# A change to a kernel

A Trainium2 kernel in Tile. Each change is traced through the code before it is run; then its result is given, and at the end why.

## The inputs

From the reference program:

~~~python
D_MODEL = 1024
BATCH = 1
SEQ = 2048
DEPTH = 1
HEAD_DIM = 64
MIX_WIDTH = D_MODEL
FOX_HEADS = (MIX_WIDTH // 2) // HEAD_DIM
SWA_Q_HEADS = (MIX_WIDTH // 2) // HEAD_DIM
SWA_KV_HEADS = 2
SWA_GROUP = SWA_Q_HEADS // SWA_KV_HEADS
WINDOW = 128
Q_BLOCK = 128
ROPE_THETA = 10000.0
RMS_EPS = 1e-6
FOX_W = FOX_HEADS * HEAD_DIM
SWA_W = SWA_Q_HEADS * HEAD_DIM
SWA_KV_W = SWA_KV_HEADS * HEAD_DIM
IN_SIZES = (FOX_W, FOX_W, FOX_W, FOX_HEADS, FOX_W, SWA_W, SWA_KV_W, SWA_KV_W, SWA_W)
IN_WIDTH = FOX_W * 4 + FOX_HEADS + SWA_W * 2 + SWA_KV_W * 2
kernel_name = "hybrid_fox_swa_sink_parallel_heads"
_drawn_inputs = setup_inputs
def setup_inputs(seed: int = 0) -> dict:
    key = jax.random.key(seed)
    ks = jax.random.split(key, 12)
    x = jax.random.normal(ks[0], (BATCH, SEQ, D_MODEL), jnp.float32)
    c = jax.random.normal(ks[1], (BATCH, D_MODEL), jnp.float32)
    positions = jnp.broadcast_to(jnp.arange(SEQ, dtype=jnp.int32)[None, :], (BATCH, SEQ))
    w_ada = jax.random.normal(ks[2], (DEPTH, D_MODEL, 3 * D_MODEL), jnp.float32) * (0.5 * D_MODEL ** -0.5)
    b_ada = jax.random.normal(ks[3], (DEPTH, 3 * D_MODEL), jnp.float32) * 0.02
    g_pre = 1.0 + 0.1 * jax.random.normal(ks[4], (DEPTH, D_MODEL), jnp.float32)
    w_in = jax.random.normal(ks[5], (DEPTH, D_MODEL, IN_WIDTH), jnp.float32) * D_MODEL ** -0.5
    b_fgate = jax.random.uniform(ks[6], (DEPTH, FOX_HEADS), jnp.float32, 1.0, 4.0)
    sinks = jax.random.normal(ks[7], (DEPTH, SWA_Q_HEADS), jnp.float32)
    w_out = jax.random.normal(ks[8], (DEPTH, MIX_WIDTH, D_MODEL), jnp.float32) * MIX_WIDTH ** -0.5
    g_post = 1.0 + 0.1 * jax.random.normal(ks[9], (DEPTH, D_MODEL), jnp.float32)
    return {"x": x, "c": c, "positions": positions, "w_ada": w_ada, "b_ada": b_ada,
            "g_pre": g_pre, "w_in": w_in, "b_fgate": b_fgate, "sinks": sinks,
            "w_out": w_out, "g_post": g_post}
def setup_inputs(seed=0):
    import zlib
    import numpy as np
    out = dict(_drawn_inputs(seed))
    spreads = {}
    factors = {'sinks': 8.0}
    for name, (base, spread) in spreads.items():
        noise = np.random.default_rng([zlib.crc32(name.encode()), seed]).standard_normal(out[name].shape)
        drawn = base * np.exp(spread * noise) if base else spread * noise
        out[name] = __import__('jax').numpy.asarray(drawn.astype(out[name].dtype))
    for name, factor in factors.items():
        out[name] = (out[name] * factor).astype(out[name].dtype)
    return out
~~~

## The kernel

This version passes the check below. Parts that the changes do not touch are left out, as marked.

~~~python
import math
from contextlib import ExitStack
import concourse.bass as bass
import concourse.tile as tile
from concourse import mybir
from concourse.bass_isa import ReduceOp
from concourse.masks import make_identity
from concourse._compat import with_exitstack
F32 = mybir.dt.float32
F32R = mybir.dt.float32r
F16 = mybir.dt.float16
BF16 = mybir.dt.bfloat16
# ... lines 13 to 16 left out
P = 128
S = 2048
D = 1024
KT = D // P
NB = S // P
CH = 512
NCH = S // CH
HALF = 1024
EPS = 1e-6
PS_SCALE = 2.0 ** -25
NEG = -1.0e30
W_AHEAD = 400
EVAC_AHEAD = 1000
ROPE_AHEAD = 300
LIFT = 10.0 * math.log(2.0)
LIFT_A = 3.0 * math.log(2.0)
XA, XB, XC = 2.0 ** 15, 2.0 ** 6, 2.0 ** -5
XM, XR, VW = 66, 69, 129
TWO_PI = 2.0 * math.pi
OFF_QA, OFF_KA, OFF_VA, OFF_FA, OFF_ZA = 0, 512, 1024, 1536, 1544
OFF_QB, OFF_KB, OFF_VB, OFF_ZB = 2056, 2568, 2696, 2824
# ... lines 38 to 54 left out
):
    nc = tc.nc
    V, A, G, PE, SP = nc.vector, nc.scalar, nc.gpsimd, nc.tensor, nc.sync
# ... lines 58 to 60 left out
    PSUM = bass.MemoryType.PSUM
    dram = ctx.enter_context(tc.tile_pool(name="dram", bufs=1, space=DRAM))
    ph1 = ExitStack()
    ps_mm = ph1.enter_context(tc.tile_pool(name="ps_mm", bufs=2, space=PSUM, reuse_waits="tile"))
    ps_s = ph1.enter_context(tc.tile_pool(name="ps_s", bufs=2, space=PSUM, reuse_waits="tile"))
    ps_pv = ph1.enter_context(tc.tile_pool(name="ps_pv", bufs=2, space=PSUM, reuse_waits="tile"))
    const = ctx.enter_context(tc.tile_pool(name="const", bufs=1))
    small = ctx.enter_context(tc.tile_pool(name="small", bufs=4))
    o_d = [dram.tile([CH, D], F32, name=f"o_d{t}") for t in range(NCH)]
    z_d = dram.tile([KT, P, S], F32, name="z_d")
    gg_d = dram.tile([P, D], F32, name="gg_d")
    def sm(n, tag):
        return small.tile([P, n], F32, tag=tag, name=tag)
# ... lines 74 to 77 left out
    def rsqrt_mean(dst, ss, n):
# ... lines 79 to 84 left out
        for it in range(3):
            t = sm(n, "rs_t")
            V.tensor_tensor(t[:], y[:], y[:], op=ALU.mult)
            V.tensor_tensor(t[:], t[:], v[:], op=ALU.mult)
            V.tensor_scalar(t[:], t[:], -0.5, 1.5, op0=ALU.mult, op1=ALU.add)
            y2 = dst if it == 2 else sm(n, "rs_y")
            V.tensor_tensor(y2[:], y[:], t[:], op=ALU.mult)
            y = y2
# ... lines 93 to 100 stand in the diff
    pH = const.tile([P, 1], F32, name="pH")
    Gp = const.tile([P, KT], F32, name="Gp")
    Shp = const.tile([P, KT], F32, name="Shp")
    def load_w(pieces, name, width=P, dst=None, floor=None):
        raw = wpool.tile([P, KT, width], F32, tag=f"wraw{width}", name=f"wr_{name}")
        o = 0
        for col0, n in pieces:
            SP.dma_start(raw[:, :, o:o + n], w_in0[:, col0:col0 + n].rearrange("(k p) n -> p k n", p=P))
            o += n
        with tc.high_priority(offset=W_AHEAD):
# ... lines 111 to 114 left out
            pw = sm(1, "w_pw")
            pow2_floor(pw[:], mx2[:], "w_p2")
            if floor is not None:
                V.tensor_tensor(pw[:], pw[:], floor[:], op=ALU.max)
            sw = sm(1, "w_sw")
            V.reciprocal(sw[:], pw[:])
# ... lines 121 to 127 stand in the diff
    def kappa(pw, name):
        kap = const.tile([P, 1], F32, name=f"kap_{name}")
        V.tensor_scalar(kap[:], pw[:], pH[:], 0.125, op0=ALU.mult, op1=ALU.mult)
        return kap
    ident = const.tile([P, P], F32, name="ident")
    identb = const.tile([P, P], BF16, name="identb")
    identh = const.tile([P, P], F16, name="identh")
    dmaskT = const.tile([P, P], BF16, name="dmaskT")
    lift = const.tile([P, 1], F32, name="lift")
    pfl = const.tile([P, 1], F32, name="pfl")
    csum = const.tile([P, 8, NB], F32, name="csum")
    dmask = const.tile([P, P], BF16, name="dmask")
    bmask = const.tile([P, 2 * P], F32, name="bmask")
    bfg = const.tile([P, 8], F32, name="bfg")
    snk = const.tile([P, 8], F32, name="snk")
    with tc.tile_pool(name="start", bufs=1) as st, tc.tile_pool(name="xin", bufs=7) as xin, \
            tc.tile_pool(name="hst", bufs=3) as hst, tc.tile_pool(name="wad", bufs=2) as wad:
# ... lines 145 to 161 left out
        pt = ps_mm.tile([P, CH], F32, tag="mm", name="pt")
# ... lines 163 to 179 left out
        pm = ps_mm.tile([P, CH], F32, tag="mm", name="pm")
# ... lines 181 to 203 left out
        early = {}
        for ci in range(NCH):
# ... lines 206 to 246 left out
        with tc.high_priority(offset=ROPE_AHEAD):
# ... lines 248 to 301 left out
            pg = ps_mm.tile([P, CH], F32, tag="mm", name="pg")
# ... lines 303 to 318 left out
        pf = ps_mm.tile([P, NB, 2, 8], F32, tag="mm", name="pf")
# ... lines 320 to 337 left out
        pc = ps_mm.tile([P, CH], F32, tag="mm", name="pc")
        PE.matmul(pc[:, 0:P], triu[:], lsf, start=True, stop=True)
        PE.matmul(pc[:, P:2 * P], ones[:], lsf, start=True, stop=True)
        cm = st.tile([P, 2, NB, 8], F32, name="cm")
        V.tensor_copy(cm[:].rearrange("p a t h -> p (a t h)"), pc[:, 0:2 * P])
        tot = st.tile([P, 8], F32, name="tot")
        V.memset(tot[:], 0.0)
# ... lines 345 to 511 stand in the diff
        n = next(n for n in order_ if n not in held)
        order_.remove(n)
        order_.append(n)
# ... lines 515 to 571 stand in the diff
        for col0, n in pieces:
            SP.dma_start(raw[:, :, o:o + n], w_in0[:, col0:col0 + n].rearrange("(k p) n -> p k n", p=P))
            o += n
        wq[key] = [raw]
    def w_max(key):
        mx = sm(1, "w_mx")
        V.tensor_reduce(mx[:], wq[key][0][:], axis=AX.XY, op=ALU.max, apply_absolute_value=True)
# ... lines 579 to 585 stand in the diff
        if floor:
            V.tensor_tensor(pw[:], pw[:], pfl[:], op=ALU.max)
# ... lines 588 to 614 stand in the diff
            if k == 0:
                st_[0] = bank(True)
            whl, ps = wq[key], bk[st_[0]][:]
            for n, (a, b) in enumerate(((0, 0), (0, 1), (1, 0))):
# ... lines 619 to 633 stand in the diff
                SP.dma_start(T[0:64, 2:4, cols_], stg[64:128, :, :])
                SP.dma_start(T[64:128, 1, cols_], stg[0:64, 1, :])
# ... lines 636 to 654 stand in the diff
                cv2 = sm(NB, "a_cv")
                V.scalar_tensor_tensor(cv2[:], lk[:, :, col], -x_, cv[:], op0=ALU.mult, op1=ALU.add)
                cv = cv2
    def key_rows(hd, c_):
        ext_rows(lk[:, 4 * c_:4 * c_ + 4, :], Ts[hd % 2][64:XR, 2, c_ * CH:(c_ + 1) * CH])
    mxt = {}
    def max_units(hd, ci):
        T = Ts[hd % 2]
# ... lines 663 to 689 left out
        us = [lambda u=u, pc=pc: seg(u, pc) for u in range(4) for pc in range(ci + 1)]
        us[-1] = lambda f=us[-1]: (f(), rows())
        return us, ext
    class Step:
        def __init__(self, hd, ci, blocks, first, last):
            self.hd, self.ci, self.first, self.last = hd, ci, first, last
            self.blocks, o = [], 0
            for b in blocks:
                u0 = max(0, b - 4 * ci)
                self.blocks.append((b, u0, o))
                o += CH - u0 * P
            self.w = o
        def scores(self):
            T, ci = Ts[self.hd % 2], self.ci
            self.st = ps_st.tile([P, 2 * CH], F32, tag="st", name="sta")
            for b, u0, o in self.blocks:
                w = CH - u0 * P
                kb_ = slice(b * P, (b + 1) * P)
                qc = slice(ci * CH + u0 * P, (ci + 1) * CH)
                diag = b >= 4 * ci
                PE.matmul(self.st[:, o:o + w], T[:, 3, kb_], T[:, 1, qc], start=True, stop=False)
                PE.matmul(self.st[:, o:o + w], T[0:XR, 2, kb_], T[0:XR, 0, qc], start=False, stop=not diag)
                if diag:
# ... lines 713 to 722 stand in the diff
            hd, ph = self.hd, self.ph
            if self.first:
                self.po_[0] = ps_po.tile([P, 4, 65], F32, tag="po", name="poa")
            po = self.po_[0]
            for n, (b, u0, o) in enumerate(self.blocks):
                for u in range(u0, 4):
                    pq = slice(o + (u - u0) * P, o + (u - u0 + 1) * P)
                    PE.matmul(po[:, u, :], ph[:, 0, pq], vt[:, b, hd, 0:65],
                              start=(self.first and n == 0 and u == 0), stop=False)
                    PE.matmul(po[:, u, 0:64], ph[:, 0, pq], vt[:, b, hd, 65:VW], start=False, stop=False)
                    PE.matmul(po[:, u, :], ph[:, 1, pq], vt[:, b, hd, 0:65], start=False,
                              stop=(self.last and n == len(self.blocks) - 1))
# ... lines 735 to 741 stand in the diff
        po_ = {}
    steps = []
    for hd in range(8):
        for ci in range(NCH):
# ... lines 746 to 764 stand in the diff
            us, ext2 = max_units(hd, ci)
# ... lines 766 to 848 stand in the diff
                steps[s + 1].scores()
            stp_.exp32()
            tick()
            if s:
                steps[s - 1].low()
            for u in todo[:half]:
# ... lines 855 to 874 stand in the diff
        return ctx.enter_context(tc.tile_pool(name=name, bufs=bufs, side=side, reuse_waits="tile"))
    wo = out_pool("wo", 1, "right")
    wor = out_pool("wor", 2, "right")
    oin = out_pool("oin", 2, "left")
# ... lines 879 to 887 left out
    for t in range(NB):
        rows_ = slice(t * P, (t + 1) * P)
# ... lines 890 to 903 left out
        ss = sm(2, "y_ss")
        for n in range(2):
            py = ps_mm.tile([P, CH], F32, tag="mm", name="py")
# ... lines 907 to 921 left out
def kernel(**inputs):
# ... lines 923 to 929 left out
    for name in _INS:
        a = _np.ascontiguousarray(inputs[name])
        arrays[f"in_{name}_dram"] = a
        args.append(nc.dram_tensor(f"in_{name}_dram", a.shape, _mybir.dt.from_np(a.dtype), kind="ExternalInput").ap())
    freq = _np.array([[10000.0 ** (-(j % 32) / 32.0)] for j in range(P)], _np.float32)
    arrays["in_freq_dram"] = freq
    args.append(nc.dram_tensor("in_freq_dram", freq.shape, _mybir.dt.from_np(freq.dtype), kind="ExternalInput").ap())
# ... lines 937 to 943 left out
~~~

## The check

Each version is built for the chip and then run in the instruction-level simulator with its race detector on. The run must end, and the outputs must be finite and agree with the reference within bounds. A version can fail by a data race, a semaphore race, a deadlock, NaN or inf, wrong values, a read of memory that it has not written, or a refusal by the build. The simulator fills memory that was never written with NaN and refuses most reads of bytes that still belong to an earlier tile. Tile gives a tile its slot at its first write; tiles of one tag take their slots in the order in which the code first writes them, while other ready work may be reordered; a deadlock over slots is found when the kernel is built.

## Change 1, to the kernel above

~~~diff
--- before.py
+++ after.py
@@ -93,8 +93,9 @@
     right = ExitStack()
     hpool = right.enter_context(tc.tile_pool(name="hpool", bufs=1, side="right"))
     wpool = right.enter_context(tc.tile_pool(name="wpool", bufs=2, side="right"))
+    wpq = right.enter_context(tc.tile_pool(name="wpq", bufs=1, side="right"))
     swx = ExitStack()
-    swc = swx.enter_context(tc.tile_pool(name="swc", bufs=1, side="right"))
+    swc = swx.enter_context(tc.tile_pool(name="swc", bufs=1))
     hT = [hpool.tile([P, 2, KT, CH], F16, name=f"hT{i}") for i in range(NCH)]
     cosT = swc.tile([P, S], F32, name="cosT")
     sinT = swc.tile([P, S], F32, name="sinT")
@@ -121,7 +122,7 @@
             V.tensor_scalar(sw[:], sw[:], 2.0 ** 14, None, op0=ALU.mult)
             whl = dst
             if dst is None:
-                whl = wpool.tile([P, 2, KT, width], F16, tag=f"whl{width}", name=f"wh_{name}")
+                whl = (wpq if name == "kb" else wpool).tile([P, 2, KT, width], F16, tag=f"whl{width}", name=f"wh_{name}")
             A.activation(whl[:, 0], raw[:], AF.Identity, scale=sw[:])
             V.scalar_tensor_tensor(whl[:, 1], raw[:], sw[:], whl[:, 0], op0=ALU.mult, op1=ALU.subtract)
         return whl, pw
@@ -345,167 +346,10 @@
         for t in range(NB):
             V.tensor_tensor(csum[:, :, t], cm[:, 0, t, :], tot[:], op=ALU.add)
             V.tensor_tensor(tot[:], tot[:], cm[:, 1, t, :], op=ALU.add)
-    att = ExitStack()
-    swa = ExitStack()
-    def att_pool(name, bufs, stack=att):
-        return stack.enter_context(tc.tile_pool(name=name, bufs=bufs, reuse_waits="tile"))
-    op_ = att_pool("op", 2)
-    stp = att_pool("stp", 3)
-    abp = att_pool("abp", 4, swa)
-    kp = att_pool("kp", 5, swa)
-    vp = att_pool("vp", 3, swa)
-    php = att_pool("php", 4, swa)
-    ptp = att_pool("ptp", 3, swa)
-    def project(whl, evac):
-        for ci in range(NCH):
-            ps = ps_mm.tile([P, CH], F32, tag="mm", name="psmm")
-            for k in range(KT):
-                for n, (a, b) in enumerate(((0, 0), (0, 1), (1, 0))):
-                    PE.matmul(ps[:], whl[:, a, k, :], hT[ci][:, b, k, :],
-                              start=(k == 0 and n == 0), stop=(k == KT - 1 and n == 2))
-            with tc.high_priority(offset=EVAC_AHEAD):
-                evac(ci, ps)
-    def split_psum(ps, hi, lo):
-        A.activation(hi, ps, AF.Copy, scale=PS_SCALE)
-        V.scalar_tensor_tensor(lo, ps, PS_SCALE, hi, op0=ALU.mult, op1=ALU.subtract)
-    def stack_q(stg, dst, r0, o):
-        c_ = slice(o, o + CH)
-        SP.dma_start(dst[0:64, :, c_], stg[r0:r0 + 64, :, :])
-        SP.dma_start(dst[64:128, 0, c_], stg[r0:r0 + 64, 1, :])
-        SP.dma_start(dst[64:128, 1, c_], stg[r0:r0 + 64, 0, :])
-    def stack_k(stg, dst, r0, o):
-        SP.dma_start(dst[0:64, o:o + CH], stg[r0:r0 + 64, 0, :])
-        SP.dma_start(dst[64:128, o:o + CH], stg[r0:r0 + 64, 1, :])
-    def project_v(col0, name):
-        whl, pw = early.pop("vb") if name == "vb" else load_w([(col0, P)], name)
-        kap = kappa(pw, name)
-        tiles = []
-        def evac(ci, ps):
-            stg = stp.tile([P, 2, CH], F16, tag="st", name="stv")
-            split_psum(ps[:], stg[:, 0, :], stg[:, 1, :])
-            if ci % 2 == 0:
-                tiles.append(vp.tile([P, 2, 2, 4, P], F16, tag="v", name="vt"))
-            SP.dma_start_transpose(tiles[-1][:, ci % 2].rearrange("p a b c -> p (a b) c"),
-                                   stg[:].rearrange("p a n -> p (a n)"))
-        project(whl, evac)
-        return tiles, kap
-    def v_block(tiles, kb, hl):
-        return tiles[kb // 8][:, (kb // 4) % 2, hl, kb % 4, :]
-    def project_z(col0, kt, name):
-        whl, pw = load_w([(col0, P)], name)
-        cz = const.tile([P, 1], F32, name=f"cz_{name}")
-        V.tensor_scalar(cz[:], pw[:], pH[:], 2.0 ** -29, op0=ALU.mult, op1=ALU.mult)
-        def evac(ci, ps):
-            t = op_.tile([P, CH], F32, tag="tz", name="tz")
-            A.activation(t[:], ps[:], AF.Tanh, scale=cz[:])
-            V.scalar_tensor_tensor(t[:], t[:], 1.0, ps[:], op0=ALU.add, op1=ALU.mult)
-            SP.dma_start(z_d[kt, :, ci * CH:(ci + 1) * CH], t[:])
-        project(whl, evac)
-        return cz
-    with tc.tile_pool(name="swt", bufs=2, reuse_waits="tile") as swt, \
-            tc.tile_pool(name="sws", bufs=4, reuse_waits="tile") as sws:
-        def rope_evac(ci, ps, stg):
-            cols_ = slice(ci * CH, (ci + 1) * CH)
-            qf = swt.tile([P, CH], F32, tag="qf", name="qf")
-            A.activation(qf[:], ps[:], AF.Copy, scale=PS_SCALE)
-            qs = swt.tile([P, CH], F32, tag="qs", name="qs")
-            for r in range(4):
-                SP.dma_start(qs[32 * r:32 * r + 32, :], qf[32 * (r ^ 1):32 * (r ^ 1) + 32, :])
-            V.tensor_tensor(qf[:], qf[:], cosT[:, cols_], op=ALU.mult)
-            G.tensor_tensor(qs[:], qs[:], sinT[:, cols_], op=ALU.mult)
-            V.tensor_tensor(qf[:], qf[:], qs[:], op=ALU.add)
-            A.activation(stg[:, 0, :], qf[:], AF.Copy)
-            V.tensor_tensor(stg[:, 1, :], qf[:], stg[:, 0, :], op=ALU.subtract)
-        wk, pwk = early.pop("kb")
-        kap_k = kappa(pwk, "kb")
-        kst = [[kp.tile([P, HALF], F16, tag="k", name=f"kb{g}") for g in range(2)] for _ in range(2)]
-        def evac_kb(ci, ps):
-            stg = stp.tile([P, 2, CH], F16, tag="st", name="stk")
-            rope_evac(ci, ps, stg)
-            for g in range(2):
-                stack_k(stg, kst[ci // 2][g], 64 * g, (ci % 2) * CH)
-        project(wk, evac_kb)
-        vtl, kap_v = project_v(OFF_VB, "vb")
-        for j in range(4):
-            g = j // 2
-            wq, pwq = load_w([(OFF_QB + j * P, P)], f"qb{j}")
-            ab = {}
-            def evac_qb(ci, ps):
-                stg = stp.tile([P, 2, CH], F16, tag="st", name="stq")
-                rope_evac(ci, ps, stg)
-                for h in range(2):
-                    if ci % 2 == 0:
-                        ab[h, ci // 2] = abp.tile([P, 2, HALF], F16, tag="ab", name="ab")
-                    stack_q(stg, ab[h, ci // 2], 64 * h, (ci % 2) * CH)
-            project(wq, evac_qb)
-            kap_q = kappa(pwq, f"qb{j}")
-            cz = project_z(OFF_ZB + j * P, 4 + j, f"zb{j}")
-            scl = const.tile([P, 1], F32, name=f"scl_b{j}")
-            V.tensor_scalar(scl[:], kap_q[:], kap_k[:], 0.125, op0=ALU.mult, op1=ALU.mult)
-            fac = const.tile([P, 1], F32, name=f"fac_b{j}")
-            V.tensor_tensor(fac[:], kap_v[:], cz[:], op=ALU.mult)
-            for i in range(NB):
-                k0 = max(i - 1, 0)
-                w = (i + 1 - k0) * P
-                nk = w // P
-                moff = 2 * P - w
-                pss = ps_s.tile([P, 2, 2 * P], F32, tag="s", name="pss")
-                sm_ = sws.tile([P, 2, 2 * P], F32, tag="ss", name="sm_")
-                m = sm(2, "b_m")
-                for h in range(2):
-                    q = ab[h, i // 8]
-                    qo = (i % 8) * P
-                    spans = [(k0, i + 1)] if (k0 // 8 == i // 8) else [(k0, i), (i, i + 1)]
-                    for a_, b_ in spans:
-                        kk = kst[a_ // 8][g][:, (a_ % 8) * P:(a_ % 8) * P + (b_ - a_) * P]
-                        for n in range(2):
-                            PE.matmul(pss[:, h, (a_ - k0) * P:(b_ - k0) * P], q[:, n, qo:qo + P], kk,
-                                      start=(n == 0), stop=(n == 1))
-                    V.tensor_tensor_reduce(sm_[:, h, :w], pss[:, h, :w], bmask[:, moff:], scale=1.0, scalar=-3.0e38,
-                                           op0=ALU.add, op1=ALU.max, accum_out=m[:, h:h + 1])
-                snk2 = snk[:, 2 * j:2 * j + 2]
-                ms = sm(2, "b_ms")
-                V.scalar_tensor_tensor(ms[:], m[:], scl[:], snk2, op0=ALU.mult, op1=ALU.max)
-                nb_ = sm(2, "b_nb")
-                V.tensor_scalar(nb_[:], ms[:], -1.0, LIFT, op0=ALU.mult, op1=ALU.add)
-                es = sm(2, "b_es")
-                V.tensor_tensor(es[:], snk2, nb_[:], op=ALU.add)
-                A.activation(es[:], es[:], AF.Exp)
-                ph = php.tile([P, 2 * HALF], F16, tag="ph", name="phb")
-                rs = sm(2, "b_rs")
-                for h in range(2):
-                    A.activation(ph[:, h * w:(h + 1) * w], sm_[:, h, :w], AF.Exp, scale=scl[:], bias=nb_[:, h:h + 1])
-                    A.activation(sm_[:, h, :w], sm_[:, h, :w], AF.Exp, scale=scl[:], bias=nb_[:, h:h + 1],
-                                 accum_out=rs[:, h:h + 1])
-                V.tensor_tensor(ph[:, 2 * w:4 * w].rearrange("p (h k) -> p h k", h=2), sm_[:, :, :w],
-                                ph[:, 0:2 * w].rearrange("p (h k) -> p h k", h=2), op=ALU.subtract)
-                V.tensor_tensor(rs[:], rs[:], es[:], op=ALU.add)
-                rinv = sm(2, "b_ri")
-                V.reciprocal(rinv[:], rs[:])
-                ptt = ptp.tile([P, 16, P], F16, tag="pt", name="ptb")
-                SP.dma_start_transpose(ptt[:, :4 * nk, :], ph[:, :4 * w])
-                po = ps_pv.tile([P, 2, 64], F32, tag="pv", name="pob")
-                for h in range(2):
-                    for b in range(nk):
-                        for n, (pp_, vv) in enumerate(((0, 0), (0, 1), (1, 0))):
-                            PE.matmul(po[:, h, :], ptt[:, (pp_ * 2 + h) * nk + b, :],
-                                      v_block(vtl, k0 + b, vv)[:, 64 * g:64 * g + 64],
-                                      start=(b == 0 and n == 0), stop=(b == nk - 1 and n == 2))
-                on = op_.tile([P, P], F32, tag="on", name="on")
-                for h in range(2):
-                    V.tensor_scalar(on[:, h * 64:(h + 1) * 64], po[:, h, :], rinv[:, h:h + 1], fac[:],
-                                    op0=ALU.mult, op1=ALU.mult)
-                SP.dma_start(o_d[i // 4][(i % 4) * P:(i % 4 + 1) * P, (4 + j) * P:(5 + j) * P], on[:])
-    swx.close()
-    swa.close()
     ph1.close()
-    fox = ExitStack()
-    def fox_pool(name, bufs, **kw):
-        return fox.enter_context(tc.tile_pool(name=name, bufs=bufs, reuse_waits="tile", **kw))
-    ps_bk = fox_pool("ps_bk", 1, space=PSUM)
-    ps_st = fox_pool("ps_st", 2, space=PSUM)
-    ps_po = fox_pool("ps_po", 1, space=PSUM)
-    fxv = fox_pool("fxv", 1, side="right")
+    bkx = ExitStack()
+    ps_bk = bkx.enter_context(tc.tile_pool(name="ps_bk", bufs=1, space=PSUM, reuse_waits="tile"))
+    fxv = right.enter_context(tc.tile_pool(name="fxv", bufs=1, side="right"))
     bk = [ps_bk.tile([P, CH], F32, name=f"bk{n}") for n in range(3)]
     held, order_ = set(), [0, 1, 2]
     def bank(hold=False):
@@ -515,57 +359,20 @@
         if hold:
             held.add(n)
         return n
+    def release(n):
+        held.discard(n)
+        order_.remove(n)
+        order_.append(n)
     late = []
     def after(n, f):
         late.append([n, f])
     def tick():
-        now = [e for e in late if e[0] <= 1]
+        now = [f for n, f in late if n <= 1]
         late[:] = [[n - 1, f] for n, f in late if n > 1]
-        for _, f in now:
+        for f in now:
             f()
-    vt = fxv.tile([P, NB, 8, VW], F16, name="vt")
-    V.memset(vt[:, :, :, 64:65], 1.0)
-    kap_v = []
-    vx = ExitStack()
-    fxw = vx.enter_context(tc.tile_pool(name="fxw", bufs=1, reuse_waits="tile"))
-    whv = fxw.tile([P, 2, KT, 512], F16, name="whv")
-    def value_units(t):
-        st_ = {}
-        def unit(k):
-            if k == 0:
-                st_[0] = bank(True)
-            ci, o = t // 4, (t % 4) * P
-            for n, (a, b) in enumerate(((0, 0), (1, 0), (0, 1))):
-                PE.matmul(bk[st_[0]][:], hT[ci][:, a, k, o:o + P], whv[:, b, k, :],
-                          start=(k == 0 and n == 0), stop=(k == KT - 1 and n == 2))
-            if k == KT - 1:
-                pv8 = bk[st_[0]][:].rearrange("p (h d) -> p h d", h=8)
-                after(1, lambda: A.activation(vt[:, t, :, 0:64], pv8, AF.Copy, scale=PS_SCALE))
-                def lo():
-                    V.scalar_tensor_tensor(vt[:, t, :, 65:VW], pv8, PS_SCALE, vt[:, t, :, 0:64],
-                                           op0=ALU.mult, op1=ALU.subtract)
-                    held.discard(st_[0])
-                after(2, lo)
-        return [lambda k=k: unit(k) for k in range(KT)]
-    lk = fxv.tile([P, NB, XR], F16, name="lk")
-    V.memset(lk[:], 0.0)
-    V.memset(lk[:, :, 66:67], XA)
-    V.memset(lk[:, :, 67:68], XB)
-    lq = [fxv.tile([P, 4, XR], F16, name=f"lq{n}") for n in range(2)]
-    for n in range(2):
-        V.memset(lq[n][:], 0.0)
-        V.memset(lq[n][:, :, 64:65], XA)
-        V.memset(lq[n][:, :, 65:66], XB)
-        V.memset(lq[n][:, :, 68:69], XC)
-    def ext_rows(src, dst):
-        px = bk[bank()][:]
-        for u in range(4):
-            PE.matmul(px[0:XR, u * P:(u + 1) * P], src[:, u, :], identh[:], start=True, stop=True)
-        after(1, lambda: A.activation(dst, px[64:XR, :], AF.Copy))
-    fxq = fox_pool("fxq", 1, side="right")
-    fxz = fox_pool("fxz", 2, side="right")
-    Ts = [fxq.tile([P, 4, S], F16, name=f"T{n}") for n in range(2)]
     wq = {}
+    floors = {}
     def w_load(key, pieces):
         raw = wpool.tile([P, KT, P], F32, tag="wraw128", name=f"wr_{key}")
         o = 0
@@ -579,7 +386,7 @@
         mx2 = sm(1, "w_mx2")
         G.partition_all_reduce(mx2[:], mx[:], channels=P, reduce_op=ReduceOp.max)
         wq[key].append(mx2)
-    def w_split(key, floor, dst=None):
+    def w_split(key, floor):
         raw, mx2 = wq[key]
         pw = sm(1, "w_pw")
         pow2_floor(pw[:], mx2[:], "w_p2")
@@ -588,27 +395,39 @@
         sw = sm(1, "w_sw")
         V.reciprocal(sw[:], pw[:])
         V.tensor_scalar(sw[:], sw[:], 2.0 ** 14, None, op0=ALU.mult)
-        whl = dst
-        if dst is None:
-            whl = (wpool if floor else fxz).tile([P, 2, KT, P], F16, tag="whl128" if floor else "whlz",
-                                                 name=f"wh_{key}")[:]
+        whl = (wpq if key[0] == "q" else wpool).tile([P, 2, KT, P], F16, tag="whl128", name=f"wh_{key}")
         A.activation(whl[:, 0], raw[:], AF.Identity, scale=sw[:])
         V.scalar_tensor_tensor(whl[:, 1], raw[:], sw[:], whl[:, 0], op0=ALU.mult, op1=ALU.subtract)
         wq[key] = whl
         return pw
-    scl, isc, czs, facs = {}, {}, {}, {}
-    def w_split_qk(hd):
-        kap = kappa(w_split(f"qk{hd}", True), f"qk{hd}")
-        scl[hd] = const.tile([P, 1], F32, name=f"scl_a{hd}")
-        V.tensor_scalar(scl[hd][:], kap[:], kap[:], 0.125, op0=ALU.mult, op1=ALU.mult)
-        isc[hd] = const.tile([P, 1], F32, name=f"isc_a{hd}")
-        V.reciprocal(isc[hd][:], scl[hd][:])
-    def w_split_z(j):
-        pw = w_split(f"za{j}", False)
-        czs[j] = const.tile([P, 1], F32, name=f"cz_za{j}")
-        V.tensor_scalar(czs[j][:], pw[:], pH[:], 2.0 ** -29, op0=ALU.mult, op1=ALU.mult)
-        facs[j] = const.tile([P, 1], F32, name=f"fac_a{j}")
-        V.tensor_tensor(facs[j][:], kap_v[j][:], czs[j][:], op=ALU.mult)
+    scl, isc, czs, facs, kaps = {}, {}, {}, {}, {}
+    def col(name):
+        return const.tile([P, 1], F32, name=name)
+    def w_done(key):
+        kind, j = key[:2], key[2:]
+        pw = w_split(key, kind == "qk")
+        if kind == "qk":
+            kap = kappa(pw, key)
+            scl[key] = col(f"scl_{key}")
+            V.tensor_scalar(scl[key][:], kap[:], kap[:], 0.125, op0=ALU.mult, op1=ALU.mult)
+            isc[key] = col(f"isc_{key}")
+            V.reciprocal(isc[key][:], scl[key][:])
+        elif kind == "qb":
+            kap = kappa(pw, key)
+            scl[key] = col(f"scl_{key}")
+            V.tensor_scalar(scl[key][:], kap[:], kaps["kb"][:], 0.125, op0=ALU.mult, op1=ALU.mult)
+        elif kind == "va":
+            kaps[key] = kappa(pw, key)
+        else:
+            czs[key] = col(f"cz_{key}")
+            V.tensor_scalar(czs[key][:], pw[:], pH[:], 2.0 ** -29, op0=ALU.mult, op1=ALU.mult)
+            facs[key] = col(f"fac_{key}")
+            V.tensor_tensor(facs[key][:], kaps["vb" if kind == "zb" else f"va{j}"][:], czs[key][:], op=ALU.mult)
+    def pieces(key):
+        kind, j = key[:2], int(key[2:])
+        if kind == "qk":
+            return [(OFF_QA + j * 64, 64), (OFF_KA + j * 64, 64)]
+        return [({"qb": OFF_QB, "va": OFF_VA, "za": OFF_ZA, "zb": OFF_ZB}[kind] + j * P, P)]
     def proj_units(key, ci, evac):
         st_ = {}
         def unit(k):
@@ -619,15 +438,222 @@
                 PE.matmul(ps, whl[:, a, k, :], hT[ci][:, b, k, :],
                           start=(k == 0 and n == 0), stop=(k == KT - 1 and n == 2))
             if k == KT - 1:
-                evac(ps, lambda: held.discard(st_[0]))
+                evac(ps, lambda: release(st_[0]))
         return [lambda k=k: unit(k) for k in range(KT)]
+    def value_units(key, ci, hi, lo):
+        st_ = {}
+        def unit(n_):
+            if n_ == 0:
+                st_[0] = bank(True)
+            whl, ps = wq[key], bk[st_[0]][:]
+            u = n_ // 2
+            for k in range(4 * (n_ % 2), 4 * (n_ % 2) + 4):
+                for n, (a, b) in enumerate(((0, 0), (1, 0), (0, 1))):
+                    PE.matmul(ps[:, u * P:(u + 1) * P], hT[ci][:, a, k, u * P:(u + 1) * P], whl[:, b, k, :],
+                              start=(k == 0 and n == 0), stop=(k == KT - 1 and n == 2))
+            if n_ == 7:
+                pv4 = ps.rearrange("p (t h d) -> p t h d", t=4, h=2)
+                after(1, lambda: A.activation(hi, pv4, AF.Copy, scale=PS_SCALE))
+                def low():
+                    for h in range(2):
+                        V.scalar_tensor_tensor(lo[:, :, h], pv4[:, :, h], PS_SCALE, hi[:, :, h],
+                                               op0=ALU.mult, op1=ALU.subtract)
+                    release(st_[0])
+                after(2, low)
+        return [lambda n=n: unit(n) for n in range(8)]
+    def evac_z(kt, key, ci):
+        def evac(ps, free):
+            t = op_.tile([P, CH], F32, tag="tz", name="tz")
+            def mul():
+                V.scalar_tensor_tensor(t[:], t[:], 1.0, ps, op0=ALU.add, op1=ALU.mult)
+                free()
+                SP.dma_start(z_d[kt, :, ci * CH:(ci + 1) * CH], t[:])
+            after(1, lambda: A.activation(t[:], ps, AF.Tanh, scale=czs[key][:]))
+            after(2, mul)
+        return evac
+    vt = fxv.tile([P, NB, 8, VW], F16, name="vt")
+    lk = fxv.tile([P, NB, XR], F16, name="lk")
+    lq = [fxv.tile([P, 4, XR], F16, name=f"lq{n}") for n in range(2)]
+    for eng_, ap, val in ((V, vt[:, :, :, 64:65], 1.0), (V, lk[:], 0.0), (V, lk[:, :, 66:67], XA),
+                          (V, lk[:, :, 67:68], XB)):
+        eng_.memset(ap, val)
+    for n in range(2):
+        V.memset(lq[n][:], 0.0)
+        V.memset(lq[n][:, :, 64:65], XA)
+        V.memset(lq[n][:, :, 65:66], XB)
+        V.memset(lq[n][:, :, 68:69], XC)
+    def va_units(j, ci):
+        rows_ = slice(4 * ci, 4 * ci + 4)
+        heads = slice(2 * j, 2 * j + 2)
+        return value_units(f"va{j}", ci, vt[:, rows_, heads, 0:64], vt[:, rows_, heads, 65:VW])
+    swa = ExitStack()
+    def swa_pool(name, bufs, **kw):
+        return swa.enter_context(tc.tile_pool(name=name, bufs=bufs, reuse_waits="tile", **kw))
+    op_ = swa_pool("op", 2)
+    stp = swa_pool("stp", 2)
+    abp = swa_pool("abp", 6)
+    kvp = swa_pool("kvp", 1)
+    swt = swa_pool("swt", 1)
+    sws = swa_pool("sws", 2)
+    php = swa_pool("php", 3)
+    ptp = swa_pool("ptp", 3)
+    ps_s = swa_pool("ps_s", 3, space=PSUM)
+    ps_pv = swa_pool("ps_pv", 2, space=PSUM)
+    kst = [kvp.tile([P, S], F16, name=f"kst{g}") for g in range(2)]
+    vb = kvp.tile([P, NB, 2, P], F16, name="vb")
+    for key in ("kb", "vb"):
+        wq[key], pw = early.pop(key)
+        kaps[key] = kappa(pw, key)
+    def evac_rope(ci, finish):
+        cols_ = slice(ci * CH, (ci + 1) * CH)
+        def evac(ps, free):
+            qf = swt.tile([P, CH], F32, tag="qf", name="qf")
+            qs = swt.tile([P, CH], F32, tag="qs", name="qs")
+            stg = stp.tile([P, 2, CH], F16, tag="st", name="stb")
+            def copy():
+                A.activation(qf[:], ps, AF.Copy, scale=PS_SCALE)
+                free()
+                for r in range(4):
+                    SP.dma_start(qs[32 * r:32 * r + 32, :], qf[32 * (r ^ 1):32 * (r ^ 1) + 32, :])
+            def turn():
+                V.tensor_tensor(qf[:], qf[:], cosT[:, cols_], op=ALU.mult)
+                G.tensor_tensor(qs[:], qs[:], sinT[:, cols_], op=ALU.mult)
+            def low():
+                V.tensor_tensor(stg[:, 1, :], qf[:], stg[:, 0, :], op=ALU.subtract)
+                finish(stg)
+            after(1, copy)
+            after(3, turn)
+            after(4, lambda: V.tensor_tensor(qf[:], qf[:], qs[:], op=ALU.add))
+            after(5, lambda: A.activation(stg[:, 0, :], qf[:], AF.Copy))
+            after(6, low)
+        return evac
+    def kb_units(ci):
+        cols_ = slice(ci * CH, (ci + 1) * CH)
+        def finish(stg):
+            for g in range(2):
+                SP.dma_start(kst[g][0:64, cols_], stg[64 * g:64 * g + 64, 0, :])
+                SP.dma_start(kst[g][64:128, cols_], stg[64 * g:64 * g + 64, 1, :])
+        return proj_units("kb", ci, evac_rope(ci, finish))
+    def vb_units(ci):
+        rows_ = slice(4 * ci, 4 * ci + 4)
+        return value_units("vb", ci, vb[:, rows_, :, 0:64], vb[:, rows_, :, 64:128])
+    ab = {}
+    def qb_units(j, ci):
+        def finish(stg):
+            for h in range(2):
+                q = ab[j, ci, h] = abp.tile([P, 2, CH], F16, tag="ab", name="ab")
+                r = slice(64 * h, 64 * h + 64)
+                SP.dma_start(q[0:64, :, :], stg[r, :, :])
+                SP.dma_start(q[64:128, 0, :], stg[r, 1, :])
+                SP.dma_start(q[64:128, 1, :], stg[r, 0, :])
+        return proj_units(f"qb{j}", ci, evac_rope(ci, finish))
+    class Window:
+        def __init__(self, j, i):
+            self.j, self.i, self.g = j, i, j // 2
+            self.k0 = max(i - 1, 0)
+            self.w = (i + 1 - self.k0) * P
+            self.nk = self.w // P
+        def scores(self):
+            w, i = self.w, self.i
+            self.pss = ps_s.tile([P, 2, 2 * P], F32, tag="s", name="pss")
+            for h in range(2):
+                q = ab[self.j, i // 4, h]
+                qo = (i % 4) * P
+                for n in range(2):
+                    PE.matmul(self.pss[:, h, :w], q[:, n, qo:qo + P], kst[self.g][:, self.k0 * P:(i + 1) * P],
+                              start=(n == 0), stop=(n == 1))
+        def maxima(self):
+            w, moff = self.w, 2 * P - self.w
+            key = f"qb{self.j}"
+            self.sm_ = sws.tile([P, 2, 2 * P], F32, tag="ss", name="sm_")
+            m = sm(2, "b_m")
+            for h in range(2):
+                V.tensor_tensor_reduce(self.sm_[:, h, :w], self.pss[:, h, :w], bmask[:, moff:], scale=1.0,
+                                       scalar=-3.0e38, op0=ALU.add, op1=ALU.max, accum_out=m[:, h:h + 1])
+            snk2 = snk[:, 2 * self.j:2 * self.j + 2]
+            ms = sm(2, "b_ms")
+            V.scalar_tensor_tensor(ms[:], m[:], scl[key][:], snk2, op0=ALU.mult, op1=ALU.max)
+            self.nb = sm(2, "b_nb")
+            V.tensor_scalar(self.nb[:], ms[:], -1.0, LIFT, op0=ALU.mult, op1=ALU.add)
+            self.es = sm(2, "b_es")
+            V.tensor_tensor(self.es[:], snk2, self.nb[:], op=ALU.add)
+        def exps(self):
+            w, key, nb_ = self.w, f"qb{self.j}", self.nb
+            self.ph = php.tile([P, 8 * P], F16, tag="ph", name="phb")
+            self.rs = sm(2, "b_rs")
+            A.activation(self.es[:], self.es[:], AF.Exp)
+            for h in range(2):
+                A.activation(self.ph[:, h * w:(h + 1) * w], self.sm_[:, h, :w], AF.Exp, scale=scl[key][:],
+                             bias=nb_[:, h:h + 1])
+                A.activation(self.sm_[:, h, :w], self.sm_[:, h, :w], AF.Exp, scale=scl[key][:],
+                             bias=nb_[:, h:h + 1], accum_out=self.rs[:, h:h + 1])
+        def low(self):
+            w = self.w
+            V.tensor_tensor(self.ph[:, 2 * w:4 * w].rearrange("p (h k) -> p h k", h=2), self.sm_[:, :, :w],
+                            self.ph[:, 0:2 * w].rearrange("p (h k) -> p h k", h=2), op=ALU.subtract)
+            V.tensor_tensor(self.rs[:], self.rs[:], self.es[:], op=ALU.add)
+            self.rinv = sm(2, "b_ri")
+            V.reciprocal(self.rinv[:], self.rs[:])
+            self.ptt = ptp.tile([P, 8, P], F16, tag="pt", name="ptb")
+            SP.dma_start_transpose(self.ptt[:, :4 * self.nk, :], self.ph[:, :4 * w])
+        def pv(self):
+            nk, j, i = self.nk, self.j, self.i
+            po = ps_pv.tile([P, 2, 64], F32, tag="pv", name="pob")
+            for h in range(2):
+                for b in range(nk):
+                    for n, (pp_, vv) in enumerate(((0, 0), (0, 1), (1, 0))):
+                        PE.matmul(po[:, h, :], self.ptt[:, (pp_ * 2 + h) * nk + b, :],
+                                  vb[:, self.k0 + b, self.g, 64 * vv:64 * vv + 64],
+                                  start=(b == 0 and n == 0), stop=(b == nk - 1 and n == 2))
+            def out_():
+                on = op_.tile([P, P], F32, tag="on", name="on")
+                for h in range(2):
+                    V.tensor_scalar(on[:, h * 64:(h + 1) * 64], po[:, h, :], self.rinv[:, h:h + 1],
+                                    facs[f"zb{j}"][:], op0=ALU.mult, op1=ALU.mult)
+                SP.dma_start(o_d[i // 4][(i % 4) * P:(i % 4 + 1) * P, (4 + j) * P:(5 + j) * P], on[:])
+            after(1, out_)
+    pkeys, punits = [], []
+    def add(key, us):
+        if key not in pkeys and key not in ("kb", "vb"):
+            at = len(punits) - (24 if key[:2] == "za" else 0)
+            events.setdefault(max(at - 26, 0), []).append(lambda: w_load(key, pieces(key)))
+            events.setdefault(max(at - 16, 1), []).append(lambda: w_max(key))
+            events.setdefault(max(at - 8, 2), []).append(lambda: w_done(key))
+        if key not in pkeys:
+            pkeys.append(key)
+        punits.extend(us)
+    events = {}
+    others = []
+    for kind, j in (("zb", 0), ("zb", 1), ("va", 0), ("zb", 2), ("zb", 3), ("va", 1), ("va", 2)):
+        key = f"{kind}{j}"
+        others += [(key, va_units(j, ci) if kind == "va" else proj_units(key, ci, evac_z(4 + j, key, ci)))
+                   for ci in range(NCH)]
+    for ci in range(NCH):
+        add("kb", kb_units(ci))
+        add("vb", vb_units(ci))
+    for ci in range(3):
+        add("qb0", qb_units(0, ci))
+        add(*others[ci])
+    N_PRO = len(punits)
+    qbs = [(f"qb{c_ // 4}", qb_units(c_ // 4, c_ % 4)) for c_ in range(3, 16)]
+    n_o = 3
+    for n, (key, us) in enumerate(qbs):
+        add(key, us)
+        lim = 3 + 3 * (n + 1) // 2 if n + 1 < len(qbs) else len(others)
+        for key2, us2 in others[n_o:lim]:
+            add(key2, us2)
+        n_o = lim
+    N_SWA = len(punits)
+    for ci in range(2):
+        add("va3", va_units(3, ci))
     def evac_qk(hd, ci):
-        T, cols_ = Ts[hd % 2], slice(ci * CH, (ci + 1) * CH)
-        def evac(ps, release):
+        cols_ = slice(ci * CH, (ci + 1) * CH)
+        def evac(ps, free):
+            T = Ts[hd % 2]
             stg = stp.tile([P, 2, CH], F16, tag="st", name="stq")
             def lo():
                 V.scalar_tensor_tensor(stg[:, 1, :], ps, PS_SCALE, stg[:, 0, :], op0=ALU.mult, op1=ALU.subtract)
-                release()
+                free()
                 for n in range(2):
                     SP.dma_start(T[0:64, n, cols_], stg[0:64, 0, :])
                 SP.dma_start(T[64:128, 3, cols_], stg[64:128, 0, :])
@@ -636,19 +662,93 @@
             after(1, lambda: A.activation(stg[:, 0, :], ps, AF.Copy, scale=PS_SCALE))
             after(2, lo)
         return evac
-    def evac_z(j, ci):
-        def evac(ps, release):
-            t = op_.tile([P, CH], F32, tag="tz", name="tz")
-            def mul():
-                V.scalar_tensor_tensor(t[:], t[:], 1.0, ps, op0=ALU.add, op1=ALU.mult)
-                release()
-                SP.dma_start(z_d[j, :, ci * CH:(ci + 1) * CH], t[:])
-            after(1, lambda: A.activation(t[:], ps, AF.Tanh, scale=czs[j][:]))
-            after(2, mul)
-        return evac
+    def qk_units(hd, ci):
+        return proj_units(f"qk{hd}", ci, evac_qk(hd, ci))
+    def za_units(hd, n):
+        j, ci = hd // 2, 2 * (hd % 2) + n
+        return proj_units(f"za{j}", ci, evac_z(j, f"za{j}", ci))
+    for ci in range(NCH):
+        add("qk0", qk_units(0, ci))
+    N_QK0 = len(punits)
+    for ci in range(2, NCH):
+        add("va3", va_units(3, ci))
+    N_V3 = len(punits)
+    for hd in range(1, 9):
+        for part in range(6):
+            if part in (3, 5):
+                add(f"za{(hd - 1) // 2}", za_units(hd - 1, (part - 3) // 2))
+            elif hd < 8:
+                add(f"qk{hd}", qk_units(hd, (0, 1, 2, 0, 3)[part]))
+    windows = [Window(j, i) for j in range(4) for i in range(NB)]
+    pos = [0]
+    def fill(n, each=None):
+        for _ in range(n):
+            for f in events.pop(pos[0], []):
+                f()
+            punits[pos[0]]()
+            pos[0] += 1
+            if each:
+                each()
+    cnt = [0]
+    def tick2():
+        cnt[0] += 1
+        if cnt[0] % 2 == 0:
+            tick()
+    swa_order = tc.manual_schedule()
+    with swa_order:
+        fill(N_PRO, tick2)
+        for _ in range(4):
+            tick()
+        base = pos[0]
+        NW = len(windows)
+        windows[0].scores()
+        after(1, windows[0].maxima)
+        for n, wd in enumerate(windows):
+            goal = base + (N_SWA - base) * (n + 1) // NW
+            todo = goal - pos[0]
+            if n + 1 < NW:
+                windows[n + 1].scores()
+            if n:
+                windows[n - 1].low()
+            tick()
+            wd.exps()
+            fill(todo // 2)
+            if n >= 2:
+                windows[n - 2].pv()
+            tick()
+            fill(todo - todo // 2)
+            if n + 1 < NW:
+                windows[n + 1].maxima()
+        windows[NW - 1].low()
+        tick()
+        fill(8)
+        windows[NW - 2].pv()
+        tick()
+        fill(8)
+        windows[NW - 1].pv()
+        tick()
+        tick()
+    swa.close()
+    swx.close()
+    fox = ExitStack()
+    def fox_pool(name, bufs, **kw):
+        return fox.enter_context(tc.tile_pool(name=name, bufs=bufs, reuse_waits="tile", **kw))
+    ps_st = fox_pool("ps_st", 2, space=PSUM)
+    ps_po = fox_pool("ps_po", 1, space=PSUM)
+    op_ = fox_pool("opa", 2)
+    stp = fox_pool("stpa", 3)
+    fxq = fox_pool("fxq", 1, side="right")
+    fxp = fox_pool("fxp", 2, side="right")
+    fxh = fox_pool("fxh", 4, side="right")
+    def ext_rows(src, dst):
+        px = bk[bank()][:]
+        for u in range(4):
+            PE.matmul(px[0:XR, u * P:(u + 1) * P], src[:, u, :], identh[:], start=True, stop=True)
+        after(1, lambda: A.activation(dst, px[64:XR, :], AF.Copy))
+    Ts = [fxq.tile([P, 4, S], F16, name=f"T{n}") for n in range(2)]
     def key_limbs(hd):
         cv = sm(NB, "a_cv")
-        V.tensor_scalar(cv[:], csum[:, hd, :], isc[hd][:], None, op0=ALU.mult)
+        V.tensor_scalar(cv[:], csum[:, hd, :], isc[f"qk{hd}"][:], None, op0=ALU.mult)
         for col, x_, nx in ((64, XA, True), (65, XB, True), (68, XC, False)):
             V.tensor_scalar(lk[:, :, col], cv[:], 1.0 / x_, None, op0=ALU.mult)
             if nx:
@@ -713,10 +813,10 @@
                     PE.matmul(self.st[:, o:o + P], identb[:], dmaskT[:], start=False, stop=True)
         def exp32(self):
             self.p32 = fxp.tile([P, 2 * CH], F32, tag="p32", name="p32")
-            A.activation(self.p32[:, :self.w], self.st[:, :self.w], AF.Exp, scale=scl[self.hd][:], bias=lift[:])
+            A.activation(self.p32[:, :self.w], self.st[:, :self.w], AF.Exp, scale=scl[f"qk{self.hd}"][:], bias=lift[:])
         def exp16(self):
             self.ph = fxh.tile([P, 2, 2 * CH], F16, tag="ph", name="pha")
-            A.activation(self.ph[:, 0, :self.w], self.st[:, :self.w], AF.Exp, scale=scl[self.hd][:], bias=lift[:])
+            A.activation(self.ph[:, 0, :self.w], self.st[:, :self.w], AF.Exp, scale=scl[f"qk{self.hd}"][:], bias=lift[:])
         def low(self):
             V.tensor_tensor(self.ph[:, 1, :self.w], self.p32[:, :self.w], self.ph[:, 0, :self.w], op=ALU.subtract)
         def pv(self):
@@ -735,7 +835,7 @@
             if self.last:
                 rinv = sm(4, "a_ri")
                 V.reciprocal(rinv[:], po[:, :, 64])
-                V.tensor_scalar(rinv[:], rinv[:], facs[hd // 2][:], None, op0=ALU.mult)
+                V.tensor_scalar(rinv[:], rinv[:], facs[f"za{hd // 2}"][:], None, op0=ALU.mult)
                 on = op_.tile([P, 4, 64], F32, tag="ona", name="ona")
                 V.tensor_tensor(on[:], po[:, :, 0:64], rinv[:].unsqueeze(2).broadcast_to([P, 4, 64]), op=ALU.mult)
                 SP.dma_start(o_d[self.ci][:, hd * 64:(hd + 1) * 64].rearrange("(u p) d -> p u d", p=P), on[:])
@@ -746,19 +846,6 @@
             bl = [[b, b + 1] for b in range(0, 4 * ci + 4, 2)]
             steps += [Step(hd, ci, b, n == 0, n == len(bl) - 1) for n, b in enumerate(bl)]
     NS = len(steps) // 8
-    pj = []
-    for hd in range(8):
-        qk = [proj_units(f"qk{hd}", ci, evac_qk(hd, ci)) for ci in range(NCH)]
-        j, zc0 = hd // 2, 2 * (hd % 2)
-        z = [proj_units(f"za{j}", ci, evac_z(j, ci)) for ci in (zc0, zc0 + 1)]
-        pj.append((qk, z))
-    punits = [u for c_ in pj[0][0] for u in c_]
-    n_pro = len(punits)
-    for hd in range(1, 9):
-        qk = pj[hd][0] if hd < 8 else [[], [], [], []]
-        z = pj[hd - 1][1]
-        for c_ in (qk[0], qk[1], qk[2], z[0], qk[3], z[1]):
-            punits += c_
     munits, ext = [], None
     for hd in range(8):
         for ci in range(NCH):
@@ -766,83 +853,48 @@
             munits += us[:2] + ([ext] if ext else []) + us[2:]
             ext = ext2
     munits.append(ext)
-    M_HEAD = 44
-    def qk_pieces(hd):
-        return [(OFF_QA + hd * 64, 64), (OFF_KA + hd * 64, 64)]
+    M_HEAD, M_LEAD, PV_LAG = 44, 26, 2
     with tc.manual_schedule():
-        w_load("qk0", qk_pieces(0))
-        w_max("qk0")
-        w_split_qk(0)
-        key_limbs(0)
-        for j in range(4):
-            w_load(f"va{j}", [(OFF_VA + j * P, P)])
-            w_max(f"va{j}")
-            kap_v.append(kappa(w_split(f"va{j}", False, whv[:, :, :, j * P:(j + 1) * P]), f"va{j}"))
-        w_load("za0", [(OFF_ZA, P)])
-        w_max("za0")
-        w_split_z(0)
-        w_load("qk1", qk_pieces(1))
-        w_max("qk1")
-        w_split_qk(1)
+        mi = 0
         for n in range(2):
             for c_ in range(NCH):
                 ext_rows(lq[0], Ts[n][64:XR, 0, c_ * CH:(c_ + 1) * CH])
                 tick()
+        fill(8, tick2)
+        key_limbs(0)
         for c_ in range(NCH):
             key_rows(0, c_)
             tick()
-        for pi in range(n_pro):
-            punits[pi]()
-            tick()
-        pi, mi = n_pro, 0
-        M_LEAD = 26
-        vunits = [u for t in range(NB) for u in value_units(t)]
-        for n, u in enumerate(vunits):
-            u()
-            if n >= 12 and n % 3 == 0 and mi < M_LEAD:
+        while pos[0] < N_V3 or mi < M_LEAD:
+            if pos[0] < N_V3:
+                fill(1)
+            if mi < M_LEAD and pos[0] >= N_QK0 - 10:
                 munits[mi]()
                 mi += 1
-            tick()
-        assert mi == M_LEAD
+            tick2()
         for _ in range(3):
             tick()
-        vx.close()
-        fxp = fox_pool("fxp", 2, side="right")
-        fxh = fox_pool("fxh", 3, side="right")
         steps[0].scores()
-        p_tot = len(punits) - n_pro
+        p0, p_tot = pos[0], len(punits) - pos[0]
         w_all = sum(s.w for s in steps)
         w_acc = 0
         for s, stp_ in enumerate(steps):
             hd, r = divmod(s, NS)
             w_acc += stp_.w
-            p_goal = n_pro + min(p_tot, int(round(48 * 8 * w_acc / w_all)))
+            npn = p0 + min(p_tot, 48 * 8 * w_acc // w_all) - pos[0]
             m_goal = min(len(munits), M_LEAD + int(round((s + 1) * M_HEAD / NS)))
             todo = []
-            npn, nmn = p_goal - pi, m_goal - mi
+            nmn = m_goal - mi
             a = b = 0
             while a < npn or b < nmn:
                 if b >= nmn or (a < npn and a * nmn <= b * npn):
-                    todo.append(punits[pi + a])
+                    todo.append(lambda: fill(1))
                     a += 1
                 else:
                     todo.append(munits[mi + b])
                     b += 1
-            pi, mi = p_goal, m_goal
+            mi = m_goal
             half = (len(todo) + 1) // 2
-            j = (hd + 1) // 2
-            if r == 2 and hd + 2 < 8:
-                w_load(f"qk{hd + 2}", qk_pieces(hd + 2))
-            if r == 4 and hd % 2 == 1 and hd < 7:
-                w_load(f"za{j}", [(OFF_ZA + j * P, P)])
-            if r == 12 and hd % 2 == 1 and hd < 7:
-                w_max(f"za{j}")
-            if r == 14 and hd % 2 == 1 and hd < 7:
-                w_split_z(j)
-            if r == 13 and hd + 2 < 8:
-                w_max(f"qk{hd + 2}")
-            if r == 16 and hd + 2 < 8:
-                w_split_qk(hd + 2)
             if r == 2 and hd + 1 < 8:
                 key_limbs(hd + 1)
             if s + 1 < len(steps):
@@ -855,20 +907,21 @@
                 u()
             stp_.exp16()
             tick()
-            if s:
-                steps[s - 1].pv()
+            if s >= PV_LAG:
+                steps[s - PV_LAG].pv()
             for u in todo[half:]:
                 u()
             if 3 <= r < 7 and hd + 1 < 8:
                 key_rows(hd + 1, r - 3)
-        assert pi == len(punits) and mi == len(munits)
+        assert pos[0] == len(punits) and mi == len(munits) and not events
         tick()
         tick()
         steps[-1].low()
-        steps[-1].pv()
+        for n in range(PV_LAG, 0, -1):
+            steps[-n].pv()
     fox.close()
+    bkx.close()
     right.close()
-    att.close()
     ps_mm = ctx.enter_context(tc.tile_pool(name="ps_y", bufs=2, space=PSUM, reuse_waits="tile"))
     ps_s = ctx.enter_context(tc.tile_pool(name="ps_o", bufs=2, space=PSUM, reuse_waits="tile"))
     def out_pool(name, bufs, side):
~~~

### Trace

1. Hunks in order.
   - `swc` moves to the left side. New pool `wpq` (1 slot) holds `whl128` for `kb` and later for the q keys.
   - The old SWA section goes. `ph1` closes earlier. `bk0..2` and `fxv` open before SWA, and `release` rotates `order_`.
   - `w_done`, `pieces`, a four-token-block `value_units` and `evac_rope` arrive.
   - SWA becomes class `Window` over `kst`, `vb`, `ab`, `ps_s` (3) and `ps_pv` (2).
   - `add`/`events` place weight loads; `fill` and `tick2` pace them.
   - Fox steps use `PV_LAG` 2, string keys for `scl`/`isc`/`facs`, and `fxh` 4.

2. PSUM. In SWA: `bk` 3 banks, `ps_s` 3 x 2 KiB, `ps_pv` 2, total 8. In Fox: 3 + `ps_st` 2 x 4 KiB (4 banks) + `ps_po` 1, total 8. `swa.close()` precedes the Fox pools. Fits exactly.

3. SBUF during SWA.
   - `hT` 65536, `wpool` 16384 at width 128, `wpq` 4096, `cosT`/`sinT` 16384.
   - `fxv` 33024 + 2208 + 1104 = 36336.
   - SWA pools: `op` 5120, `stp` 4096, `abp` 12288, `kvp` 16384, `swt` 4096, `sws` 4096, `php` 6144, `ptp` 6144 = 58368.
   - The sum is 197104 bytes. The Trainium skill's SBUF page gives about 208 KiB usable, leaving roughly 15,000 bytes for `const` and `small`. Printed const masks and `csum` take about 3.2 KiB; the rest are short columns.
   - The start phase gains 4 KiB from `wpq`. Its tiles are in left-out lines, so that total cannot be formed.

4. Pool nesting. On the left, `swc` lies below `swa`, and `swa` closes first. On the right, `fxv` lies below the Fox pools, and `fox`, `bkx`, `right` close in that order. Properly nested.

5. Can a q weight take the single `wpq` slot while the older one still has reads ahead?
   - Starts: `qb0` 64, `qb1` 128, `qb2` 208, `qb3` 288, `qk0` 432, `qk1` 480, `qk2` 528. `w_done` comes 8 units earlier.
   - `kb` ends at unit 55 and `qb0` is split at 56. `qb0` ends at 119; `qb1` is split at 120. `qb1` ends at 199; split at 200. `qb2` ends at 279; split at 280.
   - `qk0` ends at 463 and `qk1` is split at 472. `qk1` ends at 519 and `qk2` is split at 520.
   - `fill` runs events before the unit, so the slot is always past its last reader.

6. `wpool` slots. Raw tiles live from start-26 to start-8: `qb0` 38-56 with `zb0` 46-64, `qb1` 102-120 with `zb1` 110-128, `qb3` 262-280 with `zb3` 270-288, `va3` 390-408 with `qk0` 406-424, `qk1` and `za0` both 454-472. Never three. For `whl128`, `za0` is split at 472 beside `va3`, with `va2` finished at 415; `za1` at 568 beside `za0`. Two suffice.

7. Rope tiles have one slot: does the next `copy` come before the previous `low`? Chunk ends are at least 16 units apart. In the prologue that is 8 ticks. In the window loop it is about 6.7, so 6 or more. `low` is at tick 6 and the next `copy` at tick 7 or later. Even a tie runs the older entry first, since `late` keeps its order. Closed.

8. `ab` holds 3 chunks. Chunk 3 ends in iteration 1, its `finish` falls in iteration 4, and chunk 0 is last read by `windows[3].scores()` in iteration 2. Chunk 9 (offset 128) ends in iteration 26 and finishes at 29; chunk 6's last reader is at 26. Chunk 15 (offset 248) ends at 52 and finishes at 55; chunk 12's last reader is at 50, and its own first use is at 59. Both directions hold.

9. Window tiles. `sm_` n is written at the end of iteration n-1 and last read by `low` in n+1, before `maxima(n+2)`: two live. `ptt` is written in n+1 and read in n+2. `rinv` is read at the second tick of n+2, within four slots. After the loop `pos` is 416; two `fill(8)` reach 432. The final two ticks run `out_` and both halves of the last `va3` evacuation, so nothing pending crosses `swa.close()`.

10. Arithmetic. `q[:, 0]` is hi/lo against `kst` hi/lo; `q[:, 1]` is lo/hi: all four products. `value_units` finishes each `u` group before the next `start`. The Trainium skill's PSUM page says a start clears bits over the bank, not data, so completed groups survive. `vb` index `[k0 + b, g, 64 * vv]` matches its writer. `facs["zb0"]` at event 64 finds `kaps["vb"]`, and `za0` finds `kaps["va0"]`.

11. Does an unheld bank from `ext_rows` get reused before its deferred copy? In the lead loop `munits[k]` follows unit 453+k, with ticks after odd units. `ext` 6 is at unit 459 and ticks at once. `ext` 15 is at 468 with only one bank held (the older was released at 465), so unit 469's munit takes another bank. In the main loop the four exts per head fall in steps 1, 8, 11 and 15. Steps 1, 11 and 15 have ext last in the first half; in step 8 it is followed only by unit 20, which takes no bank. `key_rows` is followed by a tick. Closed for printed lines; the body of `seg` is left out.

12. Fox order. `qk0` c2 evacuates at 455, with DMAs at tick 457; its maxima begin at unit 466. `isc["qk0"]` exists from event 424, before `key_limbs(0)`. `PV_LAG` 2 keeps three `ph` live of four, and the tail issues both remaining `pv` calls. Events all lie below the last unit, and 352 units meet the cap, so the assert holds.

13. Forecast: no failure follows from the printed lines. The riskiest new access is the first write of the single-slot `wpq` weight, closed by `at - 8` with a full foreign chunk before each q key. Residual doubt is start-phase space and `seg`'s banks.

Verdict before the run: it passes the check (chance of passing: 77 in 100).

### Result

The version passed the check. It also gave the right result on a Trainium2 chip.

## Why change 1 passed

A near version deadlocked:

~~~text
DeadlockException: Deadlock detected!
Tile qf_1275 (needed by I-1285, InstActivation from kernel.py::514) is waiting for a slot of tag 'qf' (without tag= or offset=, a tile's tag is its name) of pool 'swt' (bufs=1); all of that tag's slots are held by qf_1241.
If the tiles on a line above must be live at the same time, raise bufs= for their tag or give some of them another tag.
  line 993, in kernel: with _tile.TileContext(nc) as tc:
~~~

From that version to this one (the hunks that bear on the fault; 2 others are left out):

~~~diff
--- before.py
+++ after.py
@@ -624,11 +624,4 @@
         punits.extend(us)
     events = {}
-    for ci in range(NCH):
-        add("kb", kb_units(ci))
-    for ci in range(NCH):
-        add("vb", vb_units(ci))
-    for ci in range(3):
-        add("qb0", qb_units(0, ci))
-    N_PRO = len(punits)
     others = []
     for kind, j in (("zb", 0), ("zb", 1), ("va", 0), ("zb", 2), ("zb", 3), ("va", 1), ("va", 2)):
@@ -636,16 +629,22 @@
         others += [(key, va_units(j, ci) if kind == "va" else proj_units(key, ci, evac_z(4 + j, key, ci)))
                    for ci in range(NCH)]
+    for ci in range(NCH):
+        add("kb", kb_units(ci))
+        add("vb", vb_units(ci))
+    for ci in range(3):
+        add("qb0", qb_units(0, ci))
+        add(*others[ci])
+    N_PRO = len(punits)
     qbs = [(f"qb{c_ // 4}", qb_units(c_ // 4, c_ % 4)) for c_ in range(3, 16)]
-    n_o = 0
+    n_o = 3
     for n, (key, us) in enumerate(qbs):
         add(key, us)
-        lim = 3 * (n + 1) // 2 if n + 1 < len(qbs) else len(others)
+        lim = 3 + 3 * (n + 1) // 2 if n + 1 < len(qbs) else len(others)
         for key2, us2 in others[n_o:lim]:
             add(key2, us2)
         n_o = lim
     N_SWA = len(punits)
-    for ci in range(NCH):
+    for ci in range(2):
         add("va3", va_units(3, ci))
-    N_V3 = len(punits)
     def evac_qk(hd, ci):
         cols_ = slice(ci * CH, (ci + 1) * CH)
@@ -689,13 +691,12 @@
                 each()
     cnt = [0]
-    def tick3():
+    def tick2():
         cnt[0] += 1
-        if cnt[0] % 3 == 0:
+        if cnt[0] % 2 == 0:
             tick()
     swa_order = tc.manual_schedule()
     with swa_order:
-        fill(N_PRO, tick3)
-        for _ in range(7):
-            fill(2)
+        fill(N_PRO, tick2)
+        for _ in range(4):
             tick()
         base = pos[0]
~~~

The easiest break is the rope staging. `swt = swa_pool("swt", 1)` gives `qf` one slot, and under `tc.manual_schedule()` the code order stands. A chunk first writes `qf` in `copy` at its first tick and last reads it in `low` at its sixth, so the next `copy` is safe after that `low`, and under this order it cannot come before the ACT cast at the fifth tick.

In this version `add("kb", kb_units(ci))` alternates with `add("vb", vb_units(ci))`, and `fill(N_PRO, tick2)` ticks every second unit. Chunk 0 evacuates in the eighth unit, so its ticks fall at counts 8, 10, 12, 14, 16 and 18. The next `kb` chunk copies at 24.

The near version ran the four `kb` chunks back to back under `tick3`. Chunk 0's ticks fell at 9, 12, 15, 18, 21 and 24, and chunk 1's `copy` came at 18. The old slot was freed only by work placed later, including an ACT cast behind that ACT copy: `qf_1275` waits while `qf_1241` holds the slot. The first two `kb` chunks are the likely pair.

In the window loop 304 units over 64 windows give 4.75 per two ticks, so a 16-unit gap still spans at least six ticks. The rule comes from the message and the code.

The trace in hindsight. The forecast was right. Step 7 decided it: it asks the question that the near version fails and closes it with the right spacing.

Step 11 recounts correctly for the first seven heads. With 20 steps per head, the goal in step 0 is 28, which takes `munits` indices 26 and 27; the first ext of the main loop has index 28 and falls in step 1, behind one unit and last in the first half. Steps 8, 11 and 15 recount correctly too. Its "four exts per head" is false for the last head, which has only two left: one in step 1 and the final one, index 351, in step 7. That one stands last in the second half, followed by `scores` and a tick. Nothing takes a bank between, so the conclusion holds.

Step 13 ranks `wpq` as the riskiest access; the near run shows that `qf` was the tight one. Step 3's start-phase space and step 11's `seg` rested on left-out lines. The pass settles both for the check, and the right result on the chip agrees.

To carry over. When deferred stages are moved onto a tick counter under a manual schedule, count the ticks between two first writes of each one-slot tag, and compare them with the delay of that tile's last reader, in the prologue as well as in the main loop.
